# A change to a kernel

A Trainium2 kernel in raw Bass for eight cores. Each change is traced through the code before it is run; then its result is given, and at the end why.

## The inputs

From the reference program:

~~~python
D_MODEL = 1024
BATCH = 1
SEQ = 2048
DEPTH = 1
MIX_WIDTH = D_MODEL
CONV_WIDTH = MIX_WIDTH // 2
SSM_WIDTH = MIX_WIDTH - CONV_WIDTH
CONV_KERNEL = 31
SSM_GROUP = 16
SSM_GROUPS = SSM_WIDTH // SSM_GROUP
SSM_STATE = 64
IN_COLS = 2 * CONV_WIDTH + SSM_WIDTH
FFN_HIDDEN = ((8 * D_MODEL + 3 * 256 - 1) // (3 * 256)) * 256
DT_MIN = 1e-3
DT_MAX = 1e-1
NORM_EPS = 1e-6
kernel_name = "hybrid_conformer_s5_parallel_encoder"
_drawn_inputs = setup_inputs
def setup_inputs(seed: int = 0) -> dict:
    key = jax.random.key(seed)
    ks = jax.random.split(key, 24)
    f32 = jnp.float32
    L2 = (DEPTH, 2)
    def nrm(k, shape, scale):
        return jax.random.normal(k, shape, f32) * scale
    def gain(k, shape):
        return 1.0 + 0.05 * jax.random.normal(k, shape, f32)
    n_idx = jnp.arange(SSM_STATE, dtype=f32)
    a_im_base = jnp.broadcast_to(math.pi * n_idx, L2 + (SSM_GROUPS, SSM_STATE))
    return {
        "x": jax.random.normal(ks[0], (BATCH, SEQ, D_MODEL), f32),
        "mix_norm_pre": gain(ks[1], (DEPTH, D_MODEL)),
        "mix_norm_post": gain(ks[2], (DEPTH, D_MODEL)),
        "w_in": nrm(ks[3], (DEPTH, D_MODEL, IN_COLS), D_MODEL ** -0.5),
        "conv_dw_w": nrm(ks[4], (DEPTH, CONV_KERNEL, CONV_WIDTH), CONV_KERNEL ** -0.5),
        "conv_dw_b": nrm(ks[5], (DEPTH, CONV_WIDTH), 0.02),
        "conv_ln_g": gain(ks[6], (DEPTH, CONV_WIDTH)),
        "conv_ln_b": nrm(ks[7], (DEPTH, CONV_WIDTH), 0.02),
        "ssm_a_re": -0.5 + 0.01 * jax.random.normal(ks[8], L2 + (SSM_GROUPS, SSM_STATE), f32),
        "ssm_a_im": a_im_base + 0.01 * jax.random.normal(ks[9], L2 + (SSM_GROUPS, SSM_STATE), f32),
        "ssm_log_dt": jax.random.uniform(ks[10], L2 + (SSM_GROUPS,), f32, math.log(DT_MIN), math.log(DT_MAX)),
        "ssm_b_re": nrm(ks[11], L2 + (SSM_GROUPS, SSM_STATE, SSM_GROUP), (2 * SSM_GROUP) ** -0.5),
        "ssm_b_im": nrm(ks[12], L2 + (SSM_GROUPS, SSM_STATE, SSM_GROUP), (2 * SSM_GROUP) ** -0.5),
        "ssm_c_re": nrm(ks[13], L2 + (SSM_GROUPS, SSM_GROUP, SSM_STATE), (2 * SSM_STATE) ** -0.5),
        "ssm_c_im": nrm(ks[14], L2 + (SSM_GROUPS, SSM_GROUP, SSM_STATE), (2 * SSM_STATE) ** -0.5),
        "ssm_d": nrm(ks[15], (DEPTH, SSM_WIDTH), 1.0),
        "ssm_glu_w": nrm(ks[16], (DEPTH, SSM_WIDTH, SSM_WIDTH), SSM_WIDTH ** -0.5),
        "ssm_glu_b": nrm(ks[17], (DEPTH, SSM_WIDTH), 0.02),
        "w_out": nrm(ks[18], (DEPTH, MIX_WIDTH, D_MODEL), MIX_WIDTH ** -0.5),
        "ffn_norm_pre": gain(ks[19], (DEPTH, D_MODEL)),
        "ffn_norm_post": gain(ks[20], (DEPTH, D_MODEL)),
        "ffn_w_gate": nrm(ks[21], (DEPTH, D_MODEL, FFN_HIDDEN), D_MODEL ** -0.5),
        "ffn_w_up": nrm(ks[22], (DEPTH, D_MODEL, FFN_HIDDEN), D_MODEL ** -0.5),
        "ffn_w_down": nrm(ks[23], (DEPTH, FFN_HIDDEN, D_MODEL), FFN_HIDDEN ** -0.5),
    }
def setup_inputs(seed=0):
    import zlib
    import numpy as np
    out = dict(_drawn_inputs(seed))
    spreads = {}
    factors = {'conv_ln_b': 4.017,
     'ssm_a_re': 200.0,
     'ssm_glu_b': 8.0,
     'ssm_a_im': 34.608,
     'ssm_log_dt': 37.296,
     'ssm_b_re': 48.248,
     'ssm_b_im': 48.28,
     'ssm_c_re': 47.488,
     'ssm_c_im': 48.432}
    for name, (base, spread) in spreads.items():
        noise = np.random.default_rng([zlib.crc32(name.encode()), seed]).standard_normal(out[name].shape)
        drawn = base * np.exp(spread * noise) if base else spread * noise
        out[name] = __import__('jax').numpy.asarray(drawn.astype(out[name].dtype))
    for name, factor in factors.items():
        out[name] = (out[name] * factor).astype(out[name].dtype)
    return out
~~~

## The kernel

This version passes the check below. Parts that the changes do not touch are left out, as marked.

~~~python
import math
from contextlib import ExitStack
import concourse.bass as bass
from concourse import mybir
F32 = mybir.dt.float32
F32R = mybir.dt.float32r
I32 = mybir.dt.int32
ALU = mybir.AluOpType
ACT = mybir.ActivationFunctionType
P = 128
CORES = 8
EPS = 1e-6
MAGIC = 12582912.0
GROUPS, GROUP = 32, 16
CONV_TAPS = 31
CH = 8
GQ = 8
GR = 4
SUP = 32
RUN = 8
LEVELS = 5
# ... lines 22 to 38 stand in the diff
        t[n] for n in ("x_own", "x_columns", "x_rows", "x_units", "w_units"))
    out = t["out"]
    TOK, D = x_own.shape
    KD = D // P
    NT = TOK // P
    TAPS, CT = CONV_TAPS, D // 2 // P
    CW = CT * P
    G, H = GROUPS, GROUP
    NP_ = P // 2
    T = x_rows.shape[0]
    NC = T // CH
    OC = TOK // CH
    RC = NC - OC
    NSUP = RC // SUP
# ... lines 53 to 58 stand in the diff
    STEPS = NBLK * KD
    BC = UB // CH
    PAIR = 2 * BC
    ROUNDS = NBLK // 2 * G // GR
    UNITS = ROUNDS // 2
    assert CH * H == P and 2 * NP_ == P and OC == SUP and NSUP == CORES - 1 and KD == 8 and NT == 2
    W_U, W_VG, W_GLU, W_OUT_C, W_OUT_S = 0, 4, 12, 14, 18
# ... lines 66 to 71 left out
        return nc.dram_tensor(name, shape, F32, kind="Internal").ap()
    u_d = scratch("u_scratch", [NBLK, G, H, CH, BC])
    t_d = scratch("t_scratch", [QUARTERS, H, 2 * CH, GQ * H])
    with ExitStack() as ctx:
        def sb(name, shape, dt=F32, scope=ctx):
            return scope.enter_context(nc.sbuf_tensor(name, shape, dt))
        def sem(name):
            return ctx.enter_context(nc.semaphore(name))
        def sems(name, n):
            return [sem(f"{name}{i}") for i in range(n)]
        def over(*layouts):
            made, sizes = [], []
            for layout in layouts:
                size = 0
                with ExitStack() as scope:
                    for name, shape, *dt in layout:
                        made.append(scope.enter_context(nc.sbuf_tensor(name, shape, *(dt or [F32]))))
                        size += -(-math.prod(shape[1:]) // 8) * 8
                sizes.append(size)
            sb("under_" + layouts[0][0][0], [P, max(sizes)])
            return made
        ident = sb("ident", [P, P])
# ... lines 94 to 100 stand in the diff
        for n, w in SMALL:
            small[n] = cst[:, at:at + w]
            at += w
        lam_re, lam_im, ldt, g_mix, g_ffn, ln_g, ln_b, glu_b, conv_b, mask = (small[n] for n in (
# ... lines 105 to 110 stand in the diff
        part = sb("part", [P, 8])
        rstd = sb("rstd", [P, 16])
        ssq_b = sb("ssq_b", [P, NBLK, 4])
        std_b = sb("std_b", [P, NBLK, 4])
        rstd_b = sb("rstd_b", [P, NBLK, 4])
        epsc = sb("epsc", [P, 1])
        halfpi = sb("halfpi", [P, 1])
        fscope = ExitStack()
        hid_hi = sb("hid_hi", [P, FT, TOK], F32R, fscope)
        hid_lo = sb("hid_lo", [P, FT, TOK], F32R, fscope)
        act_t = sb("act_t", [P, 2, TOK], F32, fscope)
        x1_diag = sb("x1_diag", [P, NT, P], F32, fscope)
        tmp = sb("tmp", [P, NT, D], F32, fscope)
        fscope.close()
# ... lines 125 to 133 stand in the diff
        pf = sb("pf", [P, 2, G, CH])
        qr_t = sb("qr_t", [P, LEVELS + 1, G])
        qi_t = sb("qi_t", [P, LEVELS + 1, 2, G])
        ar_t = sb("ar_t", [P, G, RUN])
        ai_t = sb("ai_t", [P, 2, G, RUN])
        br_t = cst[:, 0:3 * G].rearrange("p (g n) -> p g n", n=OC // RUN - 1)
        pt = sb("pt", [P, GQ, H, CH])
        sup = sb("sup", [P, 2, G, NSUP])
        b_in, own_rstd, m_in, sg = over(
# ... lines 143 to 145 left out
        pv, pvi, pw, g12, t1, t2, chunk_pw, _, ci_t, cr_t, xb, z_ch = over(
# ... lines 147 to 149 left out
            [("xb", [P, NT, D]), ("z_ch", [P, CT, TOK])])
        g1, g2 = g12[:, 0:G * H], g12[:, G * H:2 * G * H]
        gg_even, bb, pe, s_sb, z_tok = over(
            [("gg_even", [P, 2, GQ, H, CH]), ("bb", [P, 2, G, H]), ("pe", [P, 2, G, CH])],
            [("s_sb", [P, 2, 2, GQ, PAIR])],
            [("z_tok", [P, G // GR, P])])
        gg = lambda q: (gg_even, gg_odd)[q % 2]
# ... lines 157 to 167 stand in the diff
        bank2 = lambda b: ps[:, b:b + 2, :].rearrange("p a n -> p (a n)")
        raw_landed = sems("raw_landed", RAW)
# ... lines 170 to 175 stand in the diff
        names = """table_loaded small_in w_first x_first consts_in ident_zero ident_ready pool_consts row_squares hid_up squares std_ready diag_made
# ... lines 177 to 183 stand in the diff
            xb_landed gp_in mixed_ready mix_std x1_std tmp_made rows_added x1_ready part_ready
            tp2_ready hi2_done lo2_done silu_h hid_made hid_hi_done down_ready ffn_std out_stored"""
        s = {n: sem(n) for n in names.split()}
        u_landed = sems("u_landed", 2)
# ... lines 188 to 201 left out
        def direct_done(i):
            slot = place["w", i] % RAW
# ... lines 204 to 209 left out
        def weights_of_u_used(kk):
            step = STEPS - KD + 2 * kk + 1
            return x_used[step % XR], step // XR + 1
# ... lines 213 to 217 left out
        def _(sp):
            def store_u(b):
                for m in range(CT):
                    sp.wait_ge(s["u_evac"], CT * b + m + 1)
                    sp.dma_start(u_d[b, m * GQ:(m + 1) * GQ].rearrange("g h j c -> (g h) (j c)"), u_st[:, m, :])\
                        .then_inc(s["u_stored"], 16)
            def load_u(unit):
                pair, q = divmod(unit, QUARTERS)
                sp.wait_ge(s["u_stored"], 16 * CT * 2 * (pair + 1))
                if unit >= 2:
                    sp.wait_ge(s["st_ready"], 4 * (unit - 1))
                for half in range(2):
                    sp.dma_start(u_sb[:, unit % 2, :, half * BC:(half + 1) * BC],
                                 u_d[2 * pair + half, q * GQ:(q + 1) * GQ].rearrange("g h j c -> (h j) g c"))\
                        .then_inc(u_landed[unit % 2], 16)
            def load_own_u():
                sp.dma_start(u_own[:], u_d[0, :, :, :, 0:OC].rearrange("g h j c -> (h j) g c"))\
                    .then_inc(s["u_own_in"], 16)
            def store_responses():
                sp.wait_ge(s["lf_done"], QUARTERS)
# ... lines 238 to 240 left out
                sp.wait_ge(s["t_stored"], 16 * QUARTERS)
# ... lines 242 to 244 left out
            def store_lag0():
                sp.wait_ge(s["l_evac"], 1)
                sp.wait_ge(s["t_placed"], 16 * QUARTERS)
                for q in range(QUARTERS):
                    sp.dma_start(t_d[q, :, CH - 1], l0[:, q].rearrange("p g n -> p (g n)"))\
                        .then_inc(s["lag0_stored"], 16)
            def load_toeplitz(q):
                sp.wait_ge(s["lag0_stored"], 16 * QUARTERS)
                if q:
                    sp.wait_ge(s["m_laid"], q)
                else:
                    sp.wait_ge(s["own_normed"], KD)
# ... lines 257 to 262 stand in the diff
                    sp.dma_start(xb[:, n, :], x_own[n * P:(n + 1) * P, :]).then_inc(s["xb_landed"], 16)
                sp.wait_ge(s["xy_laid"], 2 * QUARTERS)
                for gain, n in ((gp_mix, "mix_norm_post"), (gp_ffn, "ffn_norm_post")):
                    sp.dma_start(gain[:], t[n][0].partition_broadcast(P)).then_inc(s["gp_in"], 16)
            load = lambda to, of: sp.dma_start(to, of).then_inc(s["consts_in"], 16)
            def load_w(kk):
                sp.dma_start(w_s[:, kk, :], w_units[W_U + kk]).then_inc(w_landed[kk], 16)
            def load_out_c(k):
                slot = out_slot(k)
                sp.wait_ge(*weights_of_u_used(slot))
# ... lines 273 to 279 stand in the diff
                      ("x", 3): (lambda: load(b_in[:], t["s5_b"][:]), lambda: load(cc[:, 0:2], t["s5_c"][:]),
                                 lambda: load(dd[:].rearrange("p g h -> p (g h)"), t["s5_d"][:])),
                      ("x", 10): (lambda: store_u(0),), ("x", 13): (lambda: store_u(1), lambda: load_u(0), lambda: load_u(1)),
# ... lines 283 to 293 stand in the diff
            for n, (kind, i) in enumerate(stream):
                units = x_units if kind == "x" else w_units
                if n >= RAW:
                    sp.wait_ge(*freed(n - RAW))
                if n == 0:
                    sp.dma_start(raw[:, n, UB:D], units[i][:, UB:D]).then_inc(raw_landed[n], 16)
                else:
                    sp.dma_start(raw[:, n % RAW, :], units[i]).then_inc(raw_landed[n % RAW], 16)
                for piece in beside.get((kind, i), ()):
                    piece()
            for n in range(2 * NT):
                cols = slice(n % 2 * 512, (n % 2 + 1) * 512)
                sp.wait_ge(s["rows_added"], 2 * NT + n + 1)
                sp.dma_start(out[n // 2 * P:(n // 2 + 1) * P, cols], xb[:, n // 2, cols]).then_inc(s["out_stored"], 16)
            sp.wait_ge(s["out_stored"], 32 * NT)
# ... lines 309 to 324 left out
        def fold_unit(engine, link_, unit, b1, b2, levels):
# ... lines 326 to 329 left out
            if levels[0] == LEVELS - 1:
                engine.wait_ge(s["st_evac"], st_evacs(2 * unit + 1, 1))
            for level in levels:
                half = n << level
                cur, prev = runs[:, :, :, SUP * n - half:], runs[:, :, :, SUP * n - 2 * half:SUP * n - half]
                of = lambda a: a.rearrange("p a g n -> p a (g n)")[:, :, 0:GQ * half]\
# ... lines 336 to 354 left out
        def low_part(engine, i):
            n = place["w", i]
            engine.wait_ge(whi_done[i % RING], splits(i))
# ... lines 358 to 374 left out
        def _(pool):
# ... lines 376 to 475 left out
            chunk_powers()
            pool.sem_inc(s["powers_made"], 1)
# ... lines 478 to 483 stand in the diff
            pool.wait_ge(s["lrstd_ready"], 1)
            pool.wait_ge(s["dev_done"], CT)
            for k in range(CT):
                pool.wait_ge(s["sq_done"], k + 1)
                pool.tensor_tensor(cv[:, k, :], cv[:, k, :], ln_rstd, ALU.mult).then_inc(s["norm_done"], 1)
# ... lines 489 to 493 left out
        def _(act):
            def scale_w(n):
                i, cols = n // 2, slice(n % 2 * UB, (n % 2 + 1) * UB)
# ... lines 497 to 500 left out
                act.activation(w_hi[:, i, cols], w_s[:, i, cols], ACT.Copy).then_inc(whi_done[i], 1)
            def split_hi(i):
                n = place["w", i]
                act.wait_ge(raw_landed[n % RAW], 16 * (n // RAW + 1))
                act.wait_ge(*done(i - RING))
                act.activation(w_hi[:, i % RING, :], raw[:, n % RAW, :], ACT.Copy).then_inc(whi_done[i % RING], 1)
# ... lines 507 to 527 left out
            def copy_bc(i):
                act.wait_ge(s["bc_ready"], i + 1)
                if i:
                    act.wait_ge(s["u_evac"], CT * i)
                act.activation(rstd_bc[:], ps[:, 4, :], ACT.Copy).then_inc(s["bc_copied"], 1)
            def evacuate_u(b, tiles=range(CT)):
                if b:
                    act.wait_ge(s["u_stored"], 16 * CT * b)
                for m in tiles:
# ... lines 537 to 541 left out
                    act.activation(u_st[:, m, :], ps[:, m, :], ACT.Copy).then_inc(s["u_raw"], 1)
            def evacuate_e(q):
                for r in range(4):
                    act.wait_ge(s["et_ready"], 4 * q + r + 1)
                    g0 = GQ * q + 4 * (r % 2)
                    act.activation(ef[:, r // 2, g0:g0 + 4, :], ps[:, 6 + r % 2, :].rearrange("p (g n) -> p g n", g=4),
                                   ACT.Copy).then_inc(s["e_evac"], 1)
# ... lines 549 to 559 left out
            def evacuate_states(r):
                unit = r // 2
                if r == 0:
                    act.wait_ge(s["l_ready"], QUARTERS)
                    act.wait_ge(s["et_ready"], 4 * QUARTERS)
                if unit >= 2:
                    act.wait_ge(s["folded"], unit - 1)
                gs = slice(GR * (r % 2), GR * (r % 2) + GR)
                g_own = slice(GR * r, GR * r + GR)
                first = OC if r < ROUNDS // 2 else 0
                for ri in range(2):
                    act.wait_ge(s["st_ready"], 2 * r + ri + 1)
                    v = ps[:, 6 + ri, :].rearrange("p (g c) -> p g c", g=GR)
                    to = s_sb[:, unit % 2, ri, gs, 0:PAIR - first]\
                        .rearrange("p g (w m) -> p g m w", w=SUP)
                    far = v[:, :, first:PAIR].rearrange("p g (m w) -> p g m w", w=SUP)
                    act.activation(to[0:NP_], far[0:NP_], ACT.Copy).then_inc(s["st_evac"], 1)
                    act.activation(to[NP_:P, :, ::-1, ::-1], far[NP_:P], ACT.Copy).then_inc(s["st_evac"], 1)
                    if first:
                        act.activation(sw[0:NP_, ri, g_own, 1:OC + 1], v[0:NP_, :, 0:OC], ACT.Copy)\
                            .then_inc(s["st_evac"], 1)
                        act.activation(sw[NP_:P, ri, g_own, OC:0:-1], v[NP_:P, :, 0:OC], ACT.Copy)\
                            .then_inc(s["st_evac"], 1)
# ... lines 583 to 589 left out
            def load_columns():
                act.wait_ge(s["squares"], 4 * NBLK)
# ... lines 592 to 594 left out
            def load_table(func, col):
                act.activation(std[:, col:col + 1], epsc[:, 0:1], func).then_inc(s["table_loaded"], 1)
# ... lines 597 to 624 left out
            evacuate_states(7)
            def gate_conv(m):
                i = W_VG + 2 * m + 1
                act.wait_ge(*direct_done(i))
                if m >= 2:
                    act.wait_ge(s["c_done"], m - 1)
                act.activation(sig[:, m % 2, :], ps[:, 2 * (m % 2) + 1, 0:CIN], ACT.Sigmoid)\
# ... lines 632 to 685 stand in the diff
            for half in range(2):
                act.wait_ge(s["y_ready"], half + 1)
                act.activation(z_tok[:, 4 * half:4 * half + 4, :].rearrange("p r n -> p (r n)"), ps[:, 4 + half, :],
                               ACT.Gelu_apprx_tanh).then_inc(s["z_done"], 1)
# ... lines 690 to 700 stand in the diff
                act.activation(sg[:, k, :], ps[:, 4 + k // 2, (k % 2) * TOK:(k % 2 + 1) * TOK], ACT.Sigmoid,
                               bias=glu_b[:, k:k + 1]).then_inc(s["gate_done"], 1)
            load_table(ACT.Sqrt, 14)
            for i in (W_FFN, W_FFN + 1):
                split_hi(i)
            def rms_of_product(n, col, bank, before, ready, made):
                for a in range(2):
                    act.wait_ge(*made[a])
# ... lines 709 to 712 left out
                act.activation(std[:, col:col + 1], ssq[:, 2 * col + 1:2 * col + 2], ACT.Sqrt, bias=part[:, col:col + 1],
                               scale=1.0 / D).then_inc(s[ready], 1)
# ... lines 715 to 726 left out
            for k in range(KD):
# ... lines 728 to 731 left out
                act.activation(t_hi[:, k, 0:TOK], ps[:, 4 + k % 4, k // 4 * TOK:(k // 4 + 1) * TOK], ACT.Copy,
                               scale=g_ffn[:, k:k + 1])\
                    .then_inc(s["hi2_done"], 1)
            for m in range(FT):
# ... lines 736 to 739 left out
                act.activation(act_t[:, m % 2, :], ps[:, 2 * (m % 2), 0:TOK], ACT.Silu).then_inc(s["silu_h"], 1)
# ... lines 741 to 749 left out
        def _(v):
            made = [0]
            def link(ins, wait=True):
                made[0] += 1
                ins.then_inc(s["dve_chain"], 1)
                if wait:
                    v.wait_ge(s["dve_chain"], made[0])
# ... lines 757 to 782 left out
            def low_w(n):
                i, cols = n // 2, slice(n % 2 * UB, (n % 2 + 1) * UB)
# ... lines 785 to 906 left out
                    v.tensor_tensor(u_st[:, m, :], u_st[:, m, :], rstd_bc[:], ALU.mult).then_inc(s["u_evac"], 1)
# ... lines 908 to 929 left out
            def fold_rest(unit):
                sum_unit(v, link, unit, t1[:], t2[:])
                v.sem_inc(s["folded"], 1)
            def scan_runs(steps):
                v.wait_ge(s["st_evac"], st_evacs(ROUNDS // 2 - 1, 1))
# ... lines 935 to 947 left out
            def scan_quarter(q):
# ... lines 949 to 982 left out
                for ri in range(2):
                    link(v.tensor_tensor(to[:, ri], to[:, ri], b1[:, ri], ALU.add), ri == 1)
                v.sem_inc(s["scanned"], 1)
            def gate_conv(m):
                v.wait_ge(s["sig_done"], m + 1)
                v.tensor_tensor(cin[:, m, :], ps[:, 2 * (m % 2), 0:CIN], sig[:, m % 2, :], ALU.mult)\
                    .then_inc(s["c_done"], 1)
# ... lines 990 to 995 stand in the diff
            discretise_3()
            low_w(5)
# ... lines 998 to 1065 left out
            fold(5)
            fold_rest(5)
            scan_quarter(1)
# ... lines 1069 to 1082 stand in the diff
            for k in range(CT):
                v.wait_ge(s["gate_done"], k + 1)
                v.wait_ge(s["z_placed"], 2)
                v.tensor_tensor(sg[:, k, :], sg[:, k, :], z_ch[:, k, :], ALU.mult).then_inc(s["s_done"], 1)
            def residual(n, col, bank, gain, before, ready, last=False):
                halves = [slice(a * 512, (a + 1) * 512) for a in range(2)]
# ... lines 1089 to 1100 left out
                for a, cols in enumerate(halves):
# ... lines 1102 to 1104 left out
                    v.scalar_tensor_tensor(out=xb[:, n, cols], in0=tmp[:, n, cols], scalar=rstd[:, col:col + 1],
                                           in1=xb[:, n, cols], op0=ALU.mult, op1=ALU.add).then_inc(s["rows_added"], 1)
# ... lines 1107 to 1132 left out
        def _(pe_):
# ... lines 1134 to 1141 left out
            def weight_ready(i):
                pe_.wait_ge(split_done[i % RING], splits(i))
# ... lines 1144 to 1186 left out
            def project_u(n):
# ... lines 1188 to 1192 left out
                for m in range(CT):
                    if kd == 0 and b:
                        pe_.wait_ge(s["u_raw"], CT * (b - 1) + m + 1)
                    cols = u_cols(kd, m)
# ... lines 1197 to 1201 left out
            def send_rstd(i):
                pe_.wait_ge(s["diag_made"], 4 * (i + 1))
                if i:
                    pe_.wait_ge(s["bc_copied"], i)
# ... lines 1206 to 1219 left out
            def chunk_states(r):
                unit = r // 2
                q, g0 = unit % QUARTERS, GR * (r % 2)
                pe_.wait_ge(u_landed[unit % 2], 32 * (unit // 2 + 1))
                pe_.wait_ge(s["e_evac"], 4 * QUARTERS)
                for ri in range(2):
                    if r:
                        pe_.wait_ge(s["st_evac"], st_evacs(r - 1, ri))
                    for n in range(GR):
                        last = pe_.matmul(ps[:, 6 + ri, n * PAIR:(n + 1) * PAIR], ef[:, ri, GQ * q + g0 + n, :],
                                          u_sb[:, unit % 2, g0 + n, :], start=True, stop=True)
                    last.then_inc(s["st_ready"], 1)
# ... lines 1232 to 1243 left out
            def project(i, bank, cols, ready=None):
# ... lines 1245 to 1247 left out
                for k in range(KD):
                    if ready:
                        ready(k)
                    last = split_product(ps[:, bank, 0:cols], (wh[:, k], wl[:, k]),
                                         (t_hi[:, k, 0:cols], t_lo[:, k, 0:cols]), True, k == 0, k == KD - 1)
                last.then_inc(used[i % RING], 1)
            def project_columns(i, bank, first):
                direct_ready(i)
                w = raw[:, place["w", i] % RAW, :].rearrange("p (k m) -> p k m", k=KD)
                for k in range(KD):
                    if first:
# ... lines 1259 to 1292 stand in the diff
                    halves = by_halves and n == NT - 1
                    steps = sorted(((a, j) for j in range(len(units)) for a in range(2)),
                                   key=lambda step: step if halves else step[::-1])
                    for a, j in steps:
# ... lines 1297 to 1301 left out
                        cols = slice(a * 512, (a + 1) * 512)
# ... lines 1303 to 1306 left out
                        if n == NT - 1 and a == 1:
                            last.then_inc(used[i % RING], 1)
# ... lines 1309 to 1311 left out
            def conv_rows(k):
                pe_.wait_ge(c_landed[k], 16)
                pe_.wait_ge(s["silu_done"], k + 1)
                for n in range(NT):
                    for a in range(2):
                        last = pe_.matmul(ps[:, 2 * n + a, :], cv[:, k, n * P:(n + 1) * P], w_c[:, out_slot(k), a * 512:(a + 1) * 512],
                                          start=k == 0, stop=False)
                last.then_inc(s["conv_rows_done"], 1)
# ... lines 1320 to 1332 left out
            pe_.wait_ge(s["st_evac"], st_evacs(ROUNDS - 1, 1))
            pe_.wait_ge(s["u_own_in"], 16)
            def y_round(r):
                q = r // 2
                pe_.wait_ge(s["xy_laid"], 2 * (q + 1))
                pe_.wait_ge(s["f_ready"], q + 1)
                pe_.wait_ge(s["m_laid"], q + 1)
                place_, g0 = f_at[q]
                quad = lambda n: ps[OC * n:OC * (n + 1), 4 + r // 4, r % 4 * P:(r % 4 + 1) * P]
                for n in range(GR):
                    pe_.matmul(quad(n), u_own[:, GR * r + n, :], m_sb[:, GR * r + n, :], start=True, stop=False)
                for ri in range(2):
                    for n in range(GR):
                        g = GR * r + n
                        last = pe_.matmul(quad(n), x_y[:, ri, g, :], place_[:, ri, g0 + g % GQ, :], start=False,
                                          stop=ri == 1)
                if r % 4 == 3:
                    last.then_inc(s["y_ready"], 1)
            def transpose_z():
                pe_.wait_ge(s["z_done"], 2)
                z = z_tok[:].rearrange("p r (h j) -> p j (r h)", j=CH)
                for j in range(CH):
# ... lines 1355 to 1374 stand in the diff
                i = W_GLU + m // 2
                direct_ready(i)
                w = raw[:, place["w", i] % RAW, :].rearrange("p (k m) -> p k m", k=CT)
                outs = slice((m % 2) * P, (m % 2 + 1) * P)
                for k in range(CT):
                    if m == 0 and k == 0:
                        pe_.wait_ge(s["z_placed"], 2)
# ... lines 1382 to 1389 stand in the diff
                for bank in range(4):
                    for k in (bank, bank + 4):
                        at = k // 4 * TOK + n * P
# ... lines 1393 to 1399 left out
            for m in range(FT):
                if m >= 2:
                    pe_.wait_ge(s["hid_made"], m - 1)
                for w in range(2):
                    project(W_FFN + 2 * m + w, 2 * (m % 2) + w, TOK, (lambda k: pe_.wait_ge(s["lo2_done"], k + 1)) if m == 0 and w == 0 else None)
# ... lines 1405 to 1409 left out
def kernel(**inputs):
# ... lines 1411 to 1413 left out
    x = np.ascontiguousarray(inputs["x"])[0]
# ... lines 1415 to 1417 left out
    layer = lambda n: np.asarray(inputs[n])[0]
    states = lambda a: np.moveaxis(a, 2, 1).reshape(P, *a.shape[1:2], *a.shape[3:])
# ... lines 1420 to 1426 stand in the diff
    arrays = {"s5_b": np.stack([states(layer("ssm_b_re")), states(layer("ssm_b_im"))], 1),
              "s5_c": np.stack([states(layer(n).swapaxes(2, 3)) for n in ("ssm_c_re", "ssm_c_im")], 1),
              "s5_d": np.tile(layer("ssm_d"), (GROUP, 1)),
              "mix_norm_post": np.asarray(inputs["mix_norm_post"]),
              "ffn_norm_post": np.asarray(inputs["ffn_norm_post"])}
    arrays = {n: np.ascontiguousarray(a) for n, a in arrays.items()}
# ... lines 1433 to 1476 left out
~~~

## The check

Each version is built for the chip and then run in the instruction-level simulator with its race detector on. The run must end, and the outputs must be finite and agree with the reference within bounds. A version can fail by a data race, a semaphore race, a deadlock, NaN or inf, wrong values, a read of memory that it has not written, or a refusal by the build. The simulator fills memory that was never written with NaN and refuses most reads of bytes that still belong to an earlier tile.

## Change 1, to the kernel above

~~~diff
--- before.py
+++ after.py
@@ -22,17 +22,16 @@
 HALO = 16
 UB = 512
 RAW, RING, XR = 4, 4, 4
-DR = 4
+SH, SPAN, SLOTS = 4, 284, 3
 E_AT = (12, 15, 18, 21)
 ROUND_AT = {22: 0, 23: 1, 24: 2, 25: 3, 26: 4, 28: 5, 30: 6}
 ROWS_AT = (7, 8, 9, 11, 12, 13, 14, 15, 16, 18, 19, 21, 22, 23, 24, 25)
 BC_AT = (9, 15, 23, 27)
 WARM, WARM_X1 = 10, 9
-TAP_CUTS = (0, 3, 8, 13, 18)
 HALF, HSIN, HABS, HCOS = 6, 7, 8, 18
 SMALL = [("a_re", GROUPS), ("a_im", GROUPS), ("log_dt", GROUPS), ("mix_norm_pre", 8), ("ffn_norm_pre", 8),
          ("conv_ln_g", 4), ("conv_ln_b", 4), ("ssm_glu_b", 4), ("conv_dw_b", 4), ("carry_mask", CORES - 1),
-         ("conv_dw_w", 4 * CONV_TAPS)]
+         ("conv_dw_w", P)]
 N_SMALL = sum(w for _, w in SMALL)
 def hybrid_encoder(nc, t):
     x_own, x_columns, x_rows, x_units, w_units = (
@@ -53,6 +52,9 @@
     NBLK = T // UB
     CIN = TOK + 2 * HALO
     TAP0 = HALO - TAPS // 2
+    LANES = P // SH
+    STRIDES = -(-TAPS // SH)
+    assert SPAN == TOK + SH * (STRIDES - 1) and TAP0 + SH - 1 + SPAN <= CIN
     FT = t["ffn_w_gate_shape"][2] // P
     QUARTERS = G // GQ
     XPB = KD // 2
@@ -94,7 +96,8 @@
         mean_w = sb("mean_w", [P, P])
         raw = sb("raw", [P, RAW, D])
         w_hi, w_c = over([("w_hi", [P, RING, D], F32R)], [("w_c", [P, CT, D])])
-        w_lo, w_s = over([("w_lo", [P, RING, D], F32R)], [("w_s", [P, XPB, D])])
+        w_lo, w_s, cin_sh = over([("w_lo", [P, RING, D], F32R)], [("w_s", [P, XPB, D])],
+                                 [("cin_sh", [P, SLOTS, SH, SPAN])])
         cst = sb("cst", [P, N_SMALL])
         at = 0
         small = {}
@@ -105,6 +108,7 @@
             "a_re", "a_im", "log_dt", "mix_norm_pre", "ffn_norm_pre", "conv_ln_g", "conv_ln_b", "ssm_glu_b",
             "conv_dw_b", "carry_mask"))
         conv_w = small["conv_dw_w"].rearrange("p (c k) -> p c k", c=CT)
+        lane = sb("lane", [P, LANES])
         cc = sb("cc", [P, 3, G, H])
         ssq = sb("ssq", [P, 16])
         std = sb("std", [P, 16])
@@ -125,9 +129,10 @@
         ef = sb("ef", [P, 2, G, P])
         f_sb, gg_odd, ccq = over([("f_sb", [P, 2, 2 * GQ, P])],
                                  [("gg_odd", [P, 2, GQ, H, CH]), ("ccq", [P, 2, G, 2, H])])
-        dd, rstd_bc, rstd_diag, turned, lf, l0, m_sb = over(
+        dd, rstd_bc, rstd_diag, turned, lf, l0, taps, m_sb = over(
             [("dd", [H, G, H]), ("rstd_bc", [P, UB]), ("rstd_diag", [P, 4, P]), ("turned", [P, 2, P]),
              ("lf", [P, QUARTERS, 2, GQ, H]), ("l0", [H, QUARTERS, GQ, H])],
+            [("taps", [P, CT, STRIDES * SH, LANES])],
             [("m_sb", [P, G, P])])
         f_at = [(f_sb, 0), (f_sb, GQ), (ef, 0), (ef, GQ)]
         u_own = sb("u_own", [P, G, OC])
@@ -157,11 +162,12 @@
         u_sb = sb("u_sb", [P, 2, GQ, PAIR])
         rows, x_cols, cin, cv, sig = over([("rows", [P, 2, D])], [("x_cols", [P, KD, CIN])],
                                           [("cin", [P, CT, CIN]), ("cv", [P, CT, TOK]), ("sig", [P, 2, CIN])])
-        x_hi, x_lo, power_tmp, bi_t, _, u_st, t_hi, t_lo, diag, cols, x_y = over(
+        x_hi, x_lo, power_tmp, bi_t, _, u_st, t_hi, t_lo, cols, x_y = over(
             [("x_hi", [P, XR, UB], F32R), ("x_lo", [P, XR, UB], F32R),
              ("power_tmp", [P, 2, P]), ("bi_t", [P, 2, G, OC // RUN - 1]), ("beside_t", [P, 64]), ("u_st", [P, CT, UB])],
-            [("t_hi", [P, KD, CIN], F32R), ("t_lo", [P, KD, CIN], F32R), ("diag", [P, DR, CT, P])],
+            [("t_hi", [P, KD, TOK], F32R), ("t_lo", [P, KD, TOK], F32R)],
             [("cols", [P, KD, CIN]), ("x_y", [P, 2, G, OC])])
+        sq = cin[:, :, 0:TOK]
         ln_std, ln_mean, ln_rstd = sig[:, 0, 0:TOK], sig[:, 1, 0:TOK], sig[:, 1, 0:TOK]
         z_by_j = z_ch[:].rearrange("p k (c j) -> p j k c", j=CH)
         ps = ctx.enter_context(nc.psum_tensor("ps", [P, 8, 512], F32))
@@ -170,6 +176,7 @@
         raw_used = sems("raw_used", RAW)
         w_landed = sems("w_landed", XPB)
         c_landed = sems("c_landed", CT)
+        shifted = sems("shifted", SLOTS)
         whi_done, split_done, used = sems("whi_done", RING), sems("split_done", RING), sems("used", RING)
         x_hi_done, x_lo_done, x_used = sems("x_hi_done", XR), sems("x_lo_done", XR), sems("x_used", XR)
         rows_landed = sems("rows_landed", 2)
@@ -177,7 +184,7 @@
             bc_ready bc_copied u_ready u_raw u_evac u_stored dve_chain act_chain angle_ready trig_ready scaled_done
             gg_made et_ready e_evac cq_zero cq_ready l_ready l_raw lt_ready lf_done lag0_ready l_evac t_stored t_placed lag0_stored
             m_landed m_laid columns_in own_rstd own_normed
-            u_own_in st_ready st_evac folded sig_done c_done diag_ready diag_used conv_pe conv_done mean_ready mean_copied
+            u_own_in st_ready st_evac folded sig_done c_done lane_ready taps_laid conv_pe conv_done mean_ready mean_copied
             dev_done conv_rows_done ssm_rows_done
             sq_done var_ready lstd_ready lrstd_ready norm_done silu_done step_powers pool_chain powers_made scanned xy_laid f_ready
             y_ready z_done zt_ready z_placed glu_ready gate_done s_done
@@ -257,6 +264,15 @@
                 for j in range(CH):
                     sp.dma_start(m_in[:, j], t_d[q, :, CH - 1 - j:2 * CH - 1 - j].rearrange("h j n -> h j n"))\
                         .then_inc(s["m_landed"], 16)
+            def shift_columns(c):
+                sp.wait_ge(s["c_done"], c + 1)
+                if c >= SLOTS:
+                    sp.wait_ge(s["conv_pe"], c - SLOTS + 1)
+                for by in range(SH):
+                    for q in range(SH):
+                        sp.dma_start(cin_sh[by * LANES:(by + 1) * LANES, c % SLOTS, q, :],
+                                     cin[q * LANES:(q + 1) * LANES, c, TAP0 + by:TAP0 + by + SPAN])\
+                            .then_inc(shifted[c % SLOTS], 16)
             def load_residual():
                 sp.wait_ge(s["scanned"], QUARTERS)
                 for n in range(NT):
@@ -273,7 +289,7 @@
                 sp.dma_start(w_c[:, slot, :], w_units[W_OUT_C + k]).then_inc(c_landed[k], 16)
             def load_out_s(k):
                 slot = out_slot(k)
-                sp.wait_ge(*weights_of_u_used(slot))
+                sp.wait_ge(s["conv_pe"], CT)
                 sp.dma_start(w_s[:, slot, :], w_units[W_OUT_S + k]).then_inc(w_landed[slot], 16)
             beside = {("x", 0): (lambda: load_w(1),), ("x", 1): (lambda: load_w(2),),
                       ("x", 2): (lambda: load_w(3),),
@@ -283,11 +299,13 @@
                       ("x", 15): (lambda: load_u(2), lambda: store_u(2)), ("w", 4): (lambda: load_u(3),),
                       ("w", 6): (load_own_u, store_responses),
                       ("w", 7): (store_lag0, lambda: store_u(3), lambda: load_u(4), lambda: load_u(5)),
-                      ("w", 12): (lambda: load_u(6), lambda: load_out_c(0)), ("w", 13): (lambda: load_out_c(1),),
-                      ("w", 22): (lambda: load_out_c(2),),
-                      ("w", 23): (lambda: load_toeplitz(0), lambda: load_out_c(3), lambda: load_toeplitz(1), lambda: load_u(7),
-                                  *(lambda k=k: load_out_s(k) for k in range(CT)), lambda: load_toeplitz(2),
-                                  lambda: load_toeplitz(3), load_residual)}
+                      ("w", 10): (lambda: shift_columns(0),), ("w", 11): (lambda: shift_columns(1),),
+                      ("w", 12): (lambda: load_u(6), lambda: load_out_c(0)),
+                      ("w", 13): (lambda: shift_columns(2), lambda: load_out_c(1)),
+                      ("w", 22): (lambda: load_out_c(2), lambda: load_u(7)),
+                      ("w", 23): (lambda: shift_columns(3), lambda: load_toeplitz(0), lambda: load_out_c(3),
+                                  lambda: load_toeplitz(1), *(lambda k=k: load_out_s(k) for k in range(CT)),
+                                  lambda: load_toeplitz(2), lambda: load_toeplitz(3), load_residual)}
             sp.dma_start(w_s[:, 0, 0:UB], w_units[W_U][:, 0:UB]).then_inc(s["w_first"], 16)
             sp.dma_start(raw[:, 0, 0:UB], x_units[0][:, 0:UB]).then_inc(s["x_first"], 16)
             sp.dma_start(w_s[:, 0, UB:D], w_units[W_U][:, UB:D]).then_inc(w_landed[0], 16)
@@ -478,6 +496,13 @@
             start_powers()
             carry_powers()
             pool.sem_inc(s["powers_made"], 1)
+            pool.wait_ge(s["lane_ready"], 1)
+            pool.wait_ge(s["lag0_stored"], 16 * QUARTERS)
+            pool.wait_ge(s["u_evac"], CT * NBLK)
+            shape = [P, STRIDES * SH, LANES]
+            for c in range(CT):
+                pool.tensor_tensor(taps[:, c], conv_w[:, c].unsqueeze(2).broadcast_to(shape),
+                                   lane[:].unsqueeze(1).broadcast_to(shape), ALU.mult).then_inc(s["taps_laid"], 1)
             pool.wait_ge(s["mean_copied"], 1)
             for k in range(CT):
                 pool.tensor_tensor(cv[:, k, :], cv[:, k, :], ln_mean, ALU.subtract).then_inc(s["dev_done"], 1)
@@ -632,54 +657,54 @@
                     .then_inc(s["sig_done"], 1)
             def lay_m(q):
                 if q == 0:
-                    act.wait_ge(s["u_evac"], CT * NBLK)
-                    act.wait_ge(s["lag0_stored"], 16 * QUARTERS)
+                    act.wait_ge(s["conv_pe"], CT)
                 act.wait_ge(s["m_landed"], 16 * CH * (q + 1))
                 act.activation(m_sb[:, GQ * q:GQ * q + GQ, :].rearrange("p g (h j) -> p g h j", j=CH),
                                m_in[:].rearrange("p j (g h) -> p g h j", g=GQ), ACT.Copy).then_inc(s["m_laid"], 1)
-            def diagonals(taps):
-                for k in taps:
-                    if k >= DR:
-                        act.wait_ge(s["diag_used"], k - DR + 1)
-                    for c in range(CT):
-                        act.activation(diag[:, k % DR, c], ident[:], ACT.Copy, scale=conv_w[:, c, k:k + 1])\
-                            .then_inc(s["diag_ready"], 1)
+            def evacuate_conv(c):
+                act.wait_ge(s["conv_pe"], c + 1)
+                act.activation(cv[:, c, :], ps[:, 4 + c // 2, c % 2 * TOK:(c % 2 + 1) * TOK], ACT.Identity,
+                               bias=conv_b[:, c:c + 1]).then_inc(s["conv_done"], 1)
             def lay_xy(q):
                 gs = slice(GQ * q, GQ * q + GQ)
                 act.wait_ge(s["scanned"], q + 1)
                 act.activation(x_y[0:NP_, :, gs, :], sw[0:NP_, :, gs, 0:OC], ACT.Copy).then_inc(s["xy_laid"], 1)
                 act.activation(x_y[NP_:P, :, gs, :], sw[NP_:P, :, gs, OC - 1::-1], ACT.Copy).then_inc(s["xy_laid"], 1)
-            cuts = (0, *TAP_CUTS, TAPS)
-            for m in range(CT):
-                gate_conv(m)
-                if m:
-                    evacuate_states(7 + m)
-                if m == CT - 1:
-                    act.wait_ge(s["u_stored"], 16 * CT * NBLK)
-                    diagonals(range(0, DR))
-            ahead = [DR, *(cut + DR for cut in TAP_CUTS)]
-            for n in range(len(TAP_CUTS)):
-                diagonals(range(ahead[n], ahead[n + 1]))
-                evacuate_states(11 + n)
-                if n % 2 == 0:
-                    lay_m(n // 2)
-            diagonals(range(ahead[-1], TAPS))
-            lay_m(QUARTERS - 1)
-            lay_xy(0)
-            lay_xy(1)
-            act.wait_ge(s["conv_pe"], 1)
-            for c in range(CT):
-                act.activation(cv[:, c, :], ps[:, c, 0:TOK], ACT.Identity, bias=conv_b[:, c:c + 1])\
-                    .then_inc(s["conv_done"], 1)
+            gate_conv(0)
+            evacuate_states(8)
+            gate_conv(1)
+            evacuate_states(9)
+            evacuate_states(10)
+            gate_conv(2)
+            evacuate_conv(0)
+            evacuate_states(11)
+            evacuate_conv(1)
+            gate_conv(3)
+            evacuate_states(12)
+            evacuate_conv(2)
+            evacuate_states(13)
+            evacuate_conv(3)
             load_table(ACT.Sqrt, 9)
             act.wait_ge(s["mean_ready"], 1)
-            act.activation(ln_mean, ps[:, 7, 0:TOK], ACT.Copy).then_inc(s["mean_copied"], 1)
-            act.wait_ge(s["m_laid"], QUARTERS)
+            act.activation(ln_mean, ps[:, 0, 0:TOK], ACT.Copy).then_inc(s["mean_copied"], 1)
             for k in range(CT):
                 act.wait_ge(s["dev_done"], k + 1)
-                act.activation(sg[:, k, :], cv[:, k, :], ACT.Square).then_inc(s["sq_done"], 1)
+                act.activation(sq[:, k, :], cv[:, k, :], ACT.Square).then_inc(s["sq_done"], 1)
             act.wait_ge(s["var_ready"], 1)
-            act.activation(ln_std, ps[:, 7, TOK:2 * TOK], ACT.Sqrt, bias=epsc[:, 0:1]).then_inc(s["lstd_ready"], 1)
+            act.activation(ln_std, ps[:, 0, TOK:2 * TOK], ACT.Sqrt, bias=epsc[:, 0:1]).then_inc(s["lstd_ready"], 1)
+            evacuate_states(14)
+            lay_m(0)
+            evacuate_states(15)
+            lay_xy(0)
+            lay_m(1)
+            load_table(ACT.Silu, 10)
+            for k in range(CT):
+                act.wait_ge(s["norm_done"], k + 1)
+                act.activation(cv[:, k, :], cv[:, k, :], ACT.Silu, scale=ln_g[:, k:k + 1], bias=ln_b[:, k:k + 1])\
+                    .then_inc(s["silu_done"], 1)
+            lay_m(2)
+            lay_xy(1)
+            lay_m(3)
             load_table(ACT.Gelu_apprx_tanh, 11)
             lay_xy(2)
             lay_xy(3)
@@ -690,11 +715,6 @@
             act.wait_ge(s["zt_ready"], 1)
             act.activation(z_by_j[:, 0:CH // 2], ps[:, 6, :].rearrange("p (j k c) -> p j k c", j=CH // 2, k=CT),
                            ACT.Copy).then_inc(s["z_placed"], 1)
-            load_table(ACT.Silu, 10)
-            for k in range(CT):
-                act.wait_ge(s["norm_done"], k + 1)
-                act.activation(cv[:, k, :], cv[:, k, :], ACT.Silu, scale=ln_g[:, k:k + 1], bias=ln_b[:, k:k + 1])\
-                    .then_inc(s["silu_done"], 1)
             load_table(ACT.Sigmoid, 12)
             for k in range(CT):
                 act.wait_ge(s["glu_ready"], 2 * (k // 2) + 2)
@@ -990,6 +1010,8 @@
             v.wait_ge(s["pool_consts"], 3)
             v.wait_ge(s["ident_ready"], 1)
             v.wait_ge(s["small_in"], 16)
+            v.tensor_reduce(lane[:], ident[:].rearrange("p (b n) -> p n b", b=SH), mybir.AxisListType.X, ALU.add)\
+                .then_inc(s["lane_ready"], 1)
             discretise_1()
             v.wait_ge(s["consts_in"], 48)
             discretise_2()
@@ -1069,14 +1091,14 @@
             output_matrices(2, 1)
             fold(6)
             fold_rest(6)
+            v.wait_ge(s["lstd_ready"], 1)
+            v.reciprocal(ln_rstd, ln_std).then_inc(s["lrstd_ready"], 1)
             output_matrices(3, 0)
             output_matrices(3, 1)
             scan_quarter(2)
             fold(7)
             fold_rest(7)
             scan_quarter(3)
-            v.wait_ge(s["lstd_ready"], 1)
-            v.reciprocal(ln_rstd, ln_std).then_inc(s["lrstd_ready"], 1)
             v.wait_ge(s["zt_ready"], 2)
             v.tensor_copy(z_by_j[:, CH // 2:CH], ps[:, 7, :].rearrange("p (j k c) -> p j k c", j=CH // 2, k=CT))\
                 .then_inc(s["z_placed"], 1)
@@ -1259,34 +1281,55 @@
                         pe_.wait_ge(s["own_normed"], k + 1)
                     last = pe_.matmul(ps[:, bank, 0:CIN], w[:, k], cols[:, k, :], start=k == 0, stop=k == KD - 1)
                 last.then_inc(direct_done(i)[0], 1)
-            def value_gate(m):
+            def value_gate(m, w):
                 if m >= 2:
                     pe_.wait_ge(s["c_done"], m - 1)
                 elif m == 1:
                     pe_.wait_ge(s["u_raw"], CT * NBLK)
                 elif m == 0:
                     pe_.wait_ge(s["u_raw"], CT * (NBLK - 1) + 2)
-                for w in range(2):
-                    project_columns(W_VG + 2 * m + w, 2 * (m % 2) + w, m == 0 and w == 0)
-            def convolve(taps):
-                for k in taps:
-                    if k == 0:
-                        pe_.wait_ge(s["c_done"], CT)
-                    pe_.wait_ge(s["diag_ready"], CT * (k + 1))
-                    for c in range(CT):
-                        last = pe_.matmul(ps[:, c, 0:TOK], diag[:, k % DR, c], cin[:, c, TAP0 + k:TAP0 + k + TOK],
-                                          start=k == 0, stop=k == TAPS - 1)
-                    last.then_inc(s["conv_pe" if k == TAPS - 1 else "diag_used"], 1)
+                project_columns(W_VG + 2 * m + w, 2 * (m % 2) + w, m == 0 and w == 0)
+            def convolve(c):
+                if c == 0:
+                    pe_.wait_ge(s["bc_copied"], NBLK)
+                    pe_.wait_ge(s["l_evac"], 1)
+                pe_.wait_ge(s["taps_laid"], c + 1)
+                pe_.wait_ge(shifted[c % SLOTS], 16 * SH * SH * (c // SLOTS + 1))
+                for j in range(STRIDES):
+                    for q in range(SH):
+                        last = pe_.matmul(ps[q * LANES:(q + 1) * LANES, 4 + c // 2, c % 2 * TOK:(c % 2 + 1) * TOK],
+                                          taps[:, c, j * SH + q, :], cin_sh[:, c % SLOTS, q, SH * j:SH * j + TOK],
+                                          start=j == 0, stop=j == STRIDES - 1)
+                last.then_inc(s["conv_pe"], 1)
+            def moments(of, cols, done_, made):
+                for k in range(CT):
+                    pe_.wait_ge(done_, k + 1)
+                    last = pe_.matmul(ps[:, 0, cols], mean_w[:], of(k), start=k == 0, stop=k == CT - 1)
+                last.then_inc(made, 1)
             chunk_states(7)
-            for m in range(CT):
-                value_gate(m)
-                if m:
-                    chunk_states(7 + m)
-            cuts = (0, *TAP_CUTS, TAPS)
-            for n in range(len(TAP_CUTS)):
-                convolve(range(cuts[n], cuts[n + 1]))
-                chunk_states(11 + n)
-            convolve(range(cuts[-2], TAPS))
+            for w in range(2):
+                value_gate(0, w)
+            value_gate(1, 0)
+            chunk_states(8)
+            value_gate(1, 1)
+            chunk_states(9)
+            value_gate(2, 0)
+            chunk_states(10)
+            value_gate(2, 1)
+            convolve(0)
+            chunk_states(11)
+            value_gate(3, 0)
+            convolve(1)
+            value_gate(3, 1)
+            chunk_states(12)
+            convolve(2)
+            chunk_states(13)
+            convolve(3)
+            pe_.wait_ge(s["c_done"], CT)
+            moments(lambda k: cv[:, k, :], slice(0, TOK), s["conv_done"], s["mean_ready"])
+            chunk_states(14)
+            moments(lambda k: sq[:, k, :], slice(TOK, 2 * TOK), s["sq_done"], s["var_ready"])
+            chunk_states(15)
             def rows_product(units, first, total, base, act_of, ready, tile_made, by_halves=False):
                 for n in range(NT):
                     toks = slice(n * P, (n + 1) * P)
@@ -1355,20 +1398,10 @@
                     last = pe_.transpose(ps[:, 6 + j // 4, j % 4 * P:(j % 4 + 1) * P], z[:, j], ident[:])
                     if j % 4 == 3:
                         last.then_inc(s["zt_ready"], 1)
-            pe_.wait_ge(s["bc_copied"], NBLK)
-            pe_.wait_ge(s["l_evac"], 1)
             for k in range(CT):
-                pe_.wait_ge(s["conv_done"], k + 1)
-                last = pe_.matmul(ps[:, 7, 0:TOK], mean_w[:], cv[:, k, :], start=k == 0, stop=k == CT - 1)
-            last.then_inc(s["mean_ready"], 1)
-            for r in range(4):
-                y_round(r)
-            for k in range(CT):
-                pe_.wait_ge(s["sq_done"], k + 1)
-                last = pe_.matmul(ps[:, 7, TOK:2 * TOK], mean_w[:], sg[:, k, :], start=k == 0, stop=k == CT - 1)
-            last.then_inc(s["var_ready"], 1)
-            pe_.wait_ge(s["lstd_ready"], 1)
-            for r in range(4, G // GR):
+                conv_rows(k)
+            pe_.wait_ge(s["conv_done"], CT)
+            for r in range(G // GR):
                 y_round(r)
             transpose_z()
             for m in range(CT):
@@ -1382,8 +1415,6 @@
                     last = pe_.matmul(ps[:, 4 + m // 2, (m % 2) * TOK:(m % 2 + 1) * TOK], w[:, k, outs], z_ch[:, k, :],
                                       start=k == 0, stop=k == CT - 1)
                 last.then_inc(s["glu_ready"], 1)
-            for k in range(CT):
-                conv_rows(k)
             ssm_rows()
             for n in range(NT):
                 pe_.wait_ge(s["x1_ready"], n + 1)
@@ -1420,7 +1451,8 @@
     channels = lambda a: a.reshape(-1, P).T
     small = {"a_re": states(layer("ssm_a_re")), "a_im": states(layer("ssm_a_im")),
              "log_dt": np.repeat(layer("ssm_log_dt"), P // 2, 0),
-             "conv_dw_w": layer("conv_dw_w").T.reshape(-1, P, CONV_TAPS).transpose(1, 0, 2).reshape(P, -1)}
+             "conv_dw_w": np.pad(layer("conv_dw_w"), ((0, -CONV_TAPS % SH), (0, 0)))
+             .reshape(-(-CONV_TAPS // SH), SH, -1, SH, P // SH).transpose(1, 4, 2, 0, 3).reshape(P, -1)}
     quads = np.arange(GROUPS * GROUP).reshape(GROUPS // GR, GR, GROUP).swapaxes(0, 1).reshape(-1)
     for n in ("mix_norm_pre", "ffn_norm_pre", "conv_ln_g", "conv_ln_b", "ssm_glu_b", "conv_dw_b"):
         small[n] = channels(layer(n)[quads] if n == "ssm_glu_b" else layer(n))
~~~

### Trace

1. The hunks, in order.
- Constants: `DR`, `TAP_CUTS` go; `SH, SPAN, SLOTS = 4, 284, 3`; `conv_dw_w` becomes 128 columns.
- Shapes: `LANES` = 32, `STRIDES` = 8.
- SBUF: `cin_sh` over `w_lo`/`w_s`; new `lane`; `taps` over `m_sb` and the `dd…l0` group; `t_hi`/`t_lo` shrink; `diag` goes; `sq` aliases `cin`.
- Semaphores: `shifted[3]`, `lane_ready`, `taps_laid` replace `diag_ready`, `diag_used`.
- SP: `shift_columns`; `load_out_s` waits on `conv_pe`; new places in `beside`.
- Pool: builds `taps`.
- ACT: `evacuate_conv`, new order, squares into `sq`, mean and variance in bank 0, Silu earlier.
- DVE: `lane` reduction; earlier reciprocal.
- PE: `convolve(c)` into banks 4 and 5, `moments`, new order.
- Host: repacked tap weights.

2. Host packing. The (31, 512) weights are padded by (-31) % 4 = 1 row and reshaped to (8, 4, 4, 32 taken as 4×32): axes j, by, c, q, lane. The transpose gives (by, lane, c, j, q), hence 128 × 128. Partition by·32+l, column c·32+4j+q, holds tap 4j+by of channel 128c+32q+l. The rearrange `(c k)` gives 32 columns per c, which matches `STRIDES * SH`.

3. `lane` sums `ident` over b, so lane[p, n] is 1 where p % 32 = n. DVE waits on `ident_ready` first, and Pool on `lane_ready`. So `taps[:, c, 4j+q, n]` keeps only n = l. `cin_sh[by*32+l, slot, q, x]` holds cin channel 32q+l at TAP0+by+x, TAP0 = 1. The matmul reads x = 4j+t, giving column 1+4j+by+t, which is tap k = 4j+by. The last index read is 28+256 = 284 long, and 1+3+284 = 288 = CIN. The padded tap multiplies finite cin by zero. The arithmetic is right.

4. Does `cin_sh` trample live weights? It needs 3·4·284 = 3408 of 4096 words. `shift_columns(0)` waits on `c_done` 1, which follows `sig_done`, then a value/gate matmul issued after every U projection. The Trainium skill's TensorE page states that matmuls complete in program order, so U's reads are finished. `load_out_s` returns to those bytes after `conv_pe` 4. The overlay closes.

5. `shifted`: 16 DMAs per c give 256. c = 0, 1, 2 use separate semaphores; c = 3 reuses slot 0 after `conv_pe` 1, and PE waits for 512. Since conv 0 already passed 256, no mixture of increments can satisfy a wait wrongly.

6. `taps` is 4·32·32 = 4096 words, equal to `m_sb`; the older group is 3328. Pool waits for `lag0_stored` and all 16 `u_evac`, covering `l0`, `lf` (through `t_stored` and `t_placed`) and `rstd_bc`. `lay_m(0)` overwrites only after `conv_pe` 4. Closed.

7. x region: `x_y` starts at word 2304 and ends at 4352, beyond `cols`. `t_lo` now begins at 2048, but it is filled in the FFN stage after x1, hence after the rows that used `x_y`. The group maximum stays 6656 words. `sq` over `cin`: the squares follow `dev_done`, the mean and `conv_done`; conv 1, 2 and 3 waited for every shift, so no DMA still reads `cin`.

8. `moments` in bank 0: `c_done` 4 ends DVE's reads of banks 0 and 2. Variance into columns 256:512 follows `sq_done`, which follows `mean_copied`, so ACT no longer reads that bank. `conv_rows` returns to bank 0 after `silu_done`, downstream of `lstd_ready`. Closed.

9. Now `convolve`. c = 0 and c = 1 both land in bank 4, columns 0:256 and 256:512, all four quadrants; c = 2 and 3 share bank 5. Does `start` of c = 1 damage c = 0? It clears bits, not data, and c = 0's accumulation is finished. Values survive.

10. Who reads the bank meanwhile? ACT's `evacuate_conv(0)` waits for `conv_pe` 1 and reads `ps[:, 4, 0:256]`. PE goes on after conv 0 with `chunk_states(11)`, `value_gate(3, 0)`, `convolve(1)`. Is there a wait that puts conv 1 after that read? Its own waits are `taps_laid` 2 and `shifted[1]` 256; the former is Pool's, the latter follows `c_done` 2. `conv_done` is not waited on.

11. Indirect orders. `chunk_states(11)` waits for `st_evac` of round 10; ACT runs `evacuate_states(10)`, then `gate_conv(2)`, then `evacuate_conv(0)`, so that wait is met before the read. `value_gate(3, 0)` waits for `c_done` 2, from `gate_conv(1)`, earlier still. Its raw weights come from SP's stream, whose printed waits at that point rest on direct matmuls. SP reaches `shift_columns(1)` without anything from `evacuate_conv(0)`. No printed chain orders the ACT read with the PE write.

12. The pair is a TensorE write and a ScalarE read of bank 4, same quadrants, different columns. The Trainium skill's PSUM page says such a pair collides even at disjoint columns of a bank × quadrant, and that the guard must be by bank. In likely timing, 8 state matmuls and 8 fp32 value matmuls stand between, longer than one 256-column copy, so a purely clock-based test could miss it.

13. Bank 5 repeats this. PE: `convolve(2)`, `chunk_states(13)`, `convolve(3)`. `chunk_states(13)` needs `evacuate_states(12)`, which ACT runs before `evacuate_conv(2)`. `shift_columns(3)` needs `c_done` 4, so `gate_conv(3)`, and `conv_pe` 1; both precede `evacuate_conv(2)`. Nothing makes conv 3 wait for that read either. By contrast, the unchanged GLU reader waits for `2 * (k // 2) + 2`, the whole bank.

14. Remaining places. `y_round` waits for `conv_done` 4 before banks 4 and 5. `load_u(7)` needs `st_ready` 24, through round 11, which needs nothing later from SP. `lay_m(0)` gates `load_toeplitz(1)`, and ACT reaches it after `evacuate_states(14)`, which needs `folded` 6, from `fold_rest(5)`. `evacuate_states(10)` now precedes `gate_conv(2)` and `gate_conv(3)` on ACT and needs `folded` 4; where DVE places `fold_rest(3)` against its gates is in left-out lines, so a deadlock there is undecided.

15. Weighing: the values, overlays and counts hold. The one fault shown by printed lines is the unordered PE write beside an ACT read in bank 4 (conv 1 against `evacuate_conv(0)`), repeated in bank 5. It is an ordering fault on every schedule, though an actual overlap is only possible. The forecast is a data race by PSUM bank, with a pass remaining possible if only simultaneous access is reported.

Verdict before the run: it fails with a data race (chance of passing: 37 in 100).

### Result

The version failed with a data race.

~~~text
PsumBankConflict: PSUM bank conflict (core 0): PE WRITE(ps) and the earlier Activation READ(ps) both use PSUM bank 4, partitions 0-31, and nothing orders them: the earlier instruction is Activation instruction #206 and engine PE is only synchronized with Activation instructions through #204.
Prior Instruction I-1241 : ACT Activation wait:S[conv_pe]>=1 out=[dt.float32@cv_set:[[1024, 128], [1, 256]]] in=[dt.float32@ps_set+2048:[[4096, 128], [1, 256]], dt.float32@cst_set+124:[[263, 128], [1, 1]], 1, 0] func=ActivationFunctionType.Identity  update:S[conv_done]++1
Current Instruction I-3602 :  PE Matmult wait:S[shifted1]>=256 out=[dt.float32@ps_set+2304:[[4096, 32], [1, 256]]] in=[dt.float32@cin_sh_set+1136:[[3408, 128], [1, 256]], dt.float32@taps_set+1024:[[4096, 128], [1, 32]]] start_tensor_calc=True stop_tensor_calc=False tile_size=(128, 32) tile_position=(0, 0) 
~~~

## Trying a fix

Steps 10 and 12 found it: I-3602, `convolve(1)`, writes bank 4 after `shifted1` 256, unordered against ACT #206, I-1241, `evacuate_conv(0)`. Step 13 names bank 5's twin. Each odd `convolve(c)` must wait for `conv_done` c, covering both banks without moving work.

~~~diff
--- before.py
+++ after.py
@@ -1294,4 +1294,6 @@
                     pe_.wait_ge(s["bc_copied"], NBLK)
                     pe_.wait_ge(s["l_evac"], 1)
+                if c % 2:
+                    pe_.wait_ge(s["conv_done"], c)
                 pe_.wait_ge(s["taps_laid"], c + 1)
                 pe_.wait_ge(shifted[c % SLOTS], 16 * SH * SH * (c // SLOTS + 1))
~~~

`conv_done` 1 and 3 follow the reads of banks 4 and 5, so both writes become ordered. No cycle is visible: ACT needs only `gate_conv(2)` and `conv_pe` 1, or `gate_conv(3)`, `evacuate_states(12)` and `conv_pe` 3, all fed by earlier PE work. ACT #206 already ran, so step 14's concern about `evacuate_states(10)` is past. The remaining risk is a later fault in left-out lines, hidden until now; a pass is likelier. Chance of passing: 82 in 100.

The patched version passed the check.

The pass shows that both new waits are met and that the printed order has no deadlock; the patched version was not run on a chip. This cures the fault, giving up the overlap of an odd chunk's products with the previous evacuation. Bank 5's wait was not tested alone. The forecast's "all fed by earlier PE work" leaves out DVE: `evacuate_states(12)` also waits for `folded` 5, which DVE raises in lines partly left out, so only the run shows that this wait is met.

## Why change 1 failed

The rule goes by bank and quadrant, as the Trainium skill's PSUM page has it; disjoint columns do not excuse an unordered pair. Before the change each chunk had its own bank, ACT read only after the last tap of all four, and the next TensorE writes there, in `conv_rows`, waited for `silu_done`.

A chip would be harmed if the two accesses overlap in time: the page measures collisions with wrong reads. No run here shows such an overlap.

The trace in hindsight. The forecast was right. Steps 10 to 12 decided it.

Step 2 is false in "(8, 4, 4, 32 taken as 4×32)": the reshape is (8, 4, 4, 4, 32), with 128 split as 4×32. Its final layout is right. Step 12's "the guard must be by bank" is too strict: the page asks for order by bank and quadrant, and by bank is its simple form. Here all four quadrants are shared, so the step's finding stands.

The result settles step 15's doubt, "if only simultaneous access is reported": missing order is enough. The patched version settles step 14's deadlock doubt, since its printed order there is the same.

Step 13's bank 5 pair is a second instance by the printed lines, which no run reported. The patched version orders it with `conv_done` 3 before `convolve(3)`.

Steps 6, 7 and 11 lean on left-out lines: the response stores, the `t_lo` writer and `freed`.

To carry over. When several accumulations are packed into one PSUM bank and evacuated one at a time, check that each later TensorE write is ordered, directly or through a chain of waits, against every evacuation that reads a quadrant it writes in that bank, since the rule goes by bank and quadrant and disjoint columns do not help.
